# A change to a kernel

A Trainium2 kernel in raw Bass. Each change is traced through the code before it is run; then its result is given, and at the end why.

## The inputs

From the reference program:

~~~python
D_MODEL = 2048
BATCH = 1
SEQ = 256
DEPTH = 1
DILATED_GROUPS = ((128, 1), (512, 4), (2048, 16))
N_ATTN_GROUPS = len(DILATED_GROUPS)
HEADS_PER_GROUP = 4
HEAD_DIM = 128
N_ATTN_HEADS = N_ATTN_GROUPS * HEADS_PER_GROUP
QKV_W = N_ATTN_HEADS * HEAD_DIM
ATTN_OUT = HEADS_PER_GROUP * HEAD_DIM
REL_BUCKETS = 32
REL_MAX_DIST = 2048
D_INNER = 2 * D_MODEL
SSM_HEAD_DIM = 64
SSM_HEADS = D_INNER // SSM_HEAD_DIM
SSM_GROUPS = 8
HEADS_PER_SSM_GROUP = SSM_HEADS // SSM_GROUPS
D_STATE = 128
CONV_K = 4
CHUNK = 128
CONV_DIM = D_INNER + 2 * SSM_GROUPS * D_STATE
D_FF = ((8 * D_MODEL // 3 + 255) // 256) * 256
SPLITS = (QKV_W, QKV_W, QKV_W, D_INNER, CONV_DIM, SSM_HEADS, D_MODEL, D_MODEL)
N_IN = sum(SPLITS)
EPS = 1e-6
BRANCH_WIDTH = D_MODEL // 2
N_BRANCH = 3
PLE_DIM = 256
NORM_EPS = 1e-6
LRU_BLOCK = 64
LRU_BLOCKS = BRANCH_WIDTH // LRU_BLOCK
CONV_WIDTH = 4
LRU_C = 8.0
NSA_HEADS = BRANCH_WIDTH // HEAD_DIM
NSA_KV_HEADS = 2
CMP_BLOCK = 32
CMP_STRIDE = 16
def setup_inputs(seed=0):
    out = dict(first_inputs(seed))
    for name, value in second_inputs(seed + 1).items():
        if name != "x":
            out[name + "_2"] = value
    return out
def setup_inputs(seed=0):
    import zlib
    import numpy as np
    out = dict(_drawn_inputs(seed))
    spreads = {}
    factors = {'b_mod': 3.621,
     'conv_b': 8.0,
     'd_skip': 4.404,
     'ssm_norm_w': 3.161,
     'conv_b_2': 2.744,
     'lru_ba_2': 52.161,
     'lru_bx_2': 22.084,
     'cmp_pos_2': 8.0,
     'nsa_q_gain_2': 8.0,
     'nsa_k_gain_2': 8.0,
     'fox_q_gain_2': 8.0,
     'fox_k_gain_2': 8.0}
    for name, (base, spread) in spreads.items():
        noise = np.random.default_rng([zlib.crc32(name.encode()), seed]).standard_normal(out[name].shape)
        drawn = base * np.exp(spread * noise) if base else spread * noise
        out[name] = jnp.asarray(drawn.astype(out[name].dtype))
    for name, factor in factors.items():
        out[name] = (out[name] * factor).astype(out[name].dtype)
    return out
~~~

## The kernel

This version passes the check below. Parts that the changes do not touch are left out, as marked.

~~~python
from contextlib import ExitStack
import numpy as np
import concourse.bass as bass
from concourse import mybir
F32 = mybir.dt.float32
F32R = mybir.dt.float32r
ALU = mybir.AluOpType
ACT = mybir.ActivationFunctionType
AX = mybir.AxisListType
P = 128
S = 256
D = 2048
DT = D // P
EPS = 1e-6
# ... lines 15 to 28 left out
C0, E0 = {}, {}
_c = _e = 0
for _n, _k, _r in PHASES:
    C0[_n], E0[_n] = _c, _e
# ... lines 33 to 49 left out
def one(i):
    return slice(i, i + 1)
def span(i, n):
    return slice(i, i + n)
def wide(i, n):
    return slice(i * n, i * n + n)
def first_and_second_block(nc, w16, w11, wm, cst_d, onehot, xt, pt, wab, cw2, out):
    ctx = ExitStack()
    with ctx:
        BASE = 16512
        CSTB = BASE + 98304
        W = CSTB + 9216
        def sb(name, shape, offset, dt=F32):
            return nc.alloc_sbuf_tensor_at(name, shape, dt, offset=offset)
        def sem(name):
            return ctx.enter_context(nc.semaphore(name))
        raw = sb("raw", [P, 4, 16, P], BASE)
        wlo = sb("wlo", [P, 4, 16, P], BASE, F32R)
        whi = sb("whi", [P, 4, 16, P], BASE + 32768, F32R)
        act2 = sb("act2", [P, DT, 2, S], BASE + 65536, F32R)
        act_hi, act_lo = act2[:, :, 0, :], act2[:, :, 1, :]
        cst = sb("cst", [P, NCST], CSTB)
        ones = sb("ones", [P, P], CSTB + 5376)
        modT = sb("modT", [P, 96], CSTB + 5888)
# ... lines 74 to 77 left out
        gain2 = sb("gain2", [P, DT], CSTB + 7616)
# ... lines 79 to 85 left out
        spl = sb("spl", [P, 8], CSTB + 7936)
        rstd = sb("rstd", [P, S], CSTB + 8192)
        def C(name, a=0, n=1):
            return cst[:, CO[name] + a:CO[name] + a + n]
        def Cd(name, a):
            return cst[:, CO[name] + a:CO[name] + a + 1]
# ... lines 92 to 124 left out
        accS = sb("accS", [P, DT, S], W + 32768)
# ... lines 126 to 139 left out
        mg2 = sb("mg2", [P, DT, 2, S], W + 59392, F32R)
        mg_hi, mg_lo = mg2[:, :, 0, :], mg2[:, :, 1, :]
# ... lines 142 to 154 stand in the diff
        accM = sb("accM", [P, DT, S], W + 16384)
        yb2 = sb("yb2", [P, 8, 2, S], W + 32768, F32R)
        yb_hi, yb_lo = yb2[:, :, 0, :], yb2[:, :, 1, :]
        R2 = W + 49152
        stat = sb("stat", [P, 6, S], R2)
        tm2 = sb("tm2", [P, 4, S], W + 98304)
        t3 = sb("t3", [P, 2, S], W + 102400)
        uc = sb("uc", [P, 8, S], R2 + 20480)
        gl = sb("gl", [P, 8, S], W + 16384)
        lw = sb("lw", [P, 4, S], R2 + 32768)
        lt = sb("lt", [P, 4, S], W + 8192)
# ... lines 166 to 172 stand in the diff
        cn = sb("cn", [P, 2, 8], CSTB + 7488)
# ... lines 174 to 197 left out
        accp = ctx.enter_context(nc.psum_tensor("accp", [P, 2, 512], F32))
        pw = ctx.enter_context(nc.psum_tensor("pw", [P, 6, 512], F32))
        x1_d = nc.dram_tensor("x1_d", [P, DT * S], F32, kind="Internal").ap()
        ac_d = nc.dram_tensor("ac_d", [SG, 8 * S], F32, kind="Internal").ap()
        x1f_d = nc.dram_tensor("x1f_d", [P, DT * S], F32, kind="Internal").ap()
# ... lines 203 to 205 left out
        bw_d = nc.dram_tensor("bw_d", [4, P, 3 * 512], F32, kind="Internal").ap()
        raw_in = [sem(f"raw_in{i}") for i in range(4)]
        hi_done = sem("hi_done")
        lo_done = sem("lo_done")
        used = sem("used")
        evac = sem("evac")
        summed = sem("summed")
        shaped = sem("shaped")
        post = sem("post")
        cst_in = sem("cst_in")
        x_in = sem("x_in")
# ... lines 217 to 221 left out
        quarter = sem("quarter")
        quarter_hi = sem("quarter_hi")
        quarter_lo = sem("quarter_lo")
# ... lines 225 to 228 left out
        mod_ok = sem("mod_ok")
        rq, rm, rv, rs = sem("rms_squares"), sem("rms_sum"), sem("rms_recip"), sem("rms_root")
        acts_ok = sem("acts_ok")
# ... lines 232 to 246 left out
        y_sc, y_h = sem("y_scaled"), sem("y_high")
# ... lines 248 to 254 stand in the diff
        uc_ok, wab_in, lru_mm, lru_g, lru_l, lru_e, lru_w, lru_q, lru_y = (sem("lru_" + n) for n in (
# ... lines 256 to 273 left out
        B2, _b = {}, 0
# ... lines 275 to 284 left out
        CLOSED = [n for n, b in enumerate(BATCH) if b[0] >= 2]
# ... lines 286 to 309 stand in the diff
            return (summed if by_dve else evac), count
        MORDER = [0, 4, 1, 5, 2, 6, 3, 7] + list(range(8, 24))
        MSTAGES = [(0, 12, mraw_a, 4), (12, 15, mraw_b, 4), (15, 18, mraw_b, 4), (18, 20, mraw_w, 2), (20, 24, mraw_c, 2)]
# ... lines 313 to 319 stand in the diff
        MDVE = {c - 2: ms for c, ms in MPIECE.items()}
# ... lines 321 to 394 left out
        def _(pe):
            def chunk(c, e, rhs, nk=16, start=True, stop=True, after=None):
                if start:
                    pe.wait_ge(*out_of(after or e - 1))
                pe.wait_ge(lo_done, c + 1)
                for k in range(nk):
                    x2 = rhs(k)
                    wh, wl = whi[:, c % 4, k, :], wlo[:, c % 4, k, :]
                    first, last = start and k == 0, stop and k == nk - 1
                    mm = product(acc_of(e), wh, wl, x2, first, last, WIDE[e])
                    if k == 7 or k == nk - 1:
                        mm.then_inc(used, 1)
# ... lines 407 to 419 left out
            def acts(k):
                return act2[:, k]
            def quarters(s):
# ... lines 423 to 425 left out
                for i in range(4):
                    acc = QACC[4 * g + i]
                    for k in range(4):
                        wh, wl = whi[:, c % 4, 4 * i + k, :], wlo[:, c % 4, 4 * i + k, :]
                        first, last = q == 0 and k == 0 and i % 2 == 0, q == 3 and k == 3
                        pe.matmul(acc, wh, act_hi[:, 4 * q + k, :], start=first, stop=False, skip_group_check=True)
                        pe.matmul(acc, wh, act_lo[:, 4 * q + k, :], start=False, stop=False, skip_group_check=True)
# ... lines 433 to 440 stand in the diff
                        if q == 0:
                            pe.wait_ge(lo_done, c + i + 1)
                        for k in range(4 * q, 4 * q + 4):
                            wh, wl = whi[:, (c + i) % 4, k, :], wlo[:, (c + i) % 4, k, :]
                            acc = acc_of(e + i)
# ... lines 446 to 466 left out
            def rms_summed(n, cols, src=ssum[:, :, :].rearrange("p a n -> p (a n)")):
                pe.wait_ge(rq, n)
                pe.matmul(pw[:, 4, 0:cols], ones[:, :], src[:, 0:cols], start=True, stop=True).then_inc(rm, 1)
# ... lines 470 to 682 left out
            for c in range(4):
                pe.wait_ge(lo_done, C0["ap"] + c + 1)
                for h in range(2):
                    e = E0["ap"] + 2 * c + h
                    pe.wait_ge(*out_of(e - 1))
                    for m in range(2):
                        for k in range(4):
                            kk, s2 = 8 * h + 4 * m + k, (C0["ap"] + c) % 4
                            acc = accp[:, e % 2, m * S:(m + 1) * S]
                            mm = product(acc, whi[:, s2, kk, :], wlo[:, s2, kk, :], att2[:, k], k == 0, k == 3, False)
                    mm.then_inc(used, 1)
            eight("ga", acts)
# ... lines 695 to 704 stand in the diff
# ... lines 705 to 712 left out
# ... lines 713 to 719 stand in the diff
                    if j in then:
                        then[j]()
            def branch_chunk(ph, n):
# ... lines 723 to 726 left out
                def rhs(k):
                    if n == 2 and ph == "a" and k == 0:
                        pe.wait_ge(acts_ok, 7)
                    if n == 2 and ph == "b" and k == 0:
                        pe.wait_ge(yb_ok, 8)
                    if n == 2 and ph == "c":
# ... lines 733 to 741 stand in the diff
# ... lines 742 to 751 left out
            def head_sum(n, cols=512):
# ... lines 753 to 755 left out
                src = hq_[:, n % 2, :] if cols == 512 else kcs[:, 0, :]
# ... lines 757 to 893 left out
        def _(act):
            def hi(c):
                if c >= CHUNKS:
                    return
                act.wait_ge(raw_in[c % 4], c // 4 * 16 + 16)
                if c >= 4:
                    act.wait_ge(used, 2 * (c - 4) + 2)
                k = KFO if C0["fo"] <= c < C0["lx"] else 16
                act.activation(whi[:, c % 4, 0:k, :], raw[:, c % 4, 0:k, :], ACT.Copy).then_inc(hi_done, 1)
            def split_hi(c):
                hi(c + 1)
            def take(c, e, out, func=ACT.Copy, n=S, rows=P, **kw):
                act.wait_ge(used, 2 * (c + SHARED[e]) + 2)
                bank, half = REGION[e]
                act.activation(out, accp[0:rows, bank, half * S:half * S + n], func, **kw).then_inc(evac, 1)
            def root(n, o, v):
                act.wait_ge(rv, n)
                act.activation(o, v, ACT.Sqrt).then_inc(rs, 1)
# ... lines 912 to 916 left out
            act.activation(sqX[:, 8:16, :], xT[:, 8:16, :], ACT.Square).then_inc(e_sq, 1)
            for n in range(2):
                act.activation(nudge[:, n:n + 1], C("c", n, 1), ACT.Copy).then_inc(silu_d, 1)
            act.activation(nudge[:, 2:3], C("c"), ACT.Copy).then_inc(s0_ev, 1)
# ... lines 921 to 927 stand in the diff
            hi(0)
            hi(1)
            def embed_take(c, h):
                act.wait_ge(used, 2 * (C0["ple"] + c) + h + 1)
# ... lines 932 to 1076 left out
            def shape(e, buf, func, **kw):
                act.wait_ge(*out_of(e + 1))
                act.activation(buf, buf, func, **kw).then_inc(shaped, 1)
# ... lines 1080 to 1091 left out
            for c in range(4):
                split_hi(C0["ap"] + c + 1)
                for h in range(2):
                    act.wait_ge(used, 2 * (C0["ap"] + c) + h + 1)
                    act.activation(accA[:, 4 * c + 2 * h:4 * c + 2 * h + 2, :],
                                   accp[:, (E0["ap"] + 2 * c + h) % 2, :].rearrange("p (m n) -> p m n", m=2),
                                   ACT.Copy).then_inc(evac, 1)
            act.wait_ge(used, 2 * C0["ga"])
# ... lines 1100 to 1105 stand in the diff
                if i in (1, 2):
                    act.wait_ge(gs_used, 4 * i)
                    gs_load(i + 1)
                for j in range(4 * i, 4 * i + 4):
                    split_hi(C0["ga"] + j + 1)
# ... lines 1111 to 1168 stand in the diff
                    m = n // 3 * 2 + n % 3
                    if m >= 4:
                        act.wait_ge(*out_of(E0["br" + ph] + (m - 4) // 2 * 4 + 2 + m % 2 + 1))
# ... lines 1172 to 1175 left out
                    take(C0["br" + ph] + n, E0["br" + ph] + n // 3 * 4 + n % 3, tm2[:, m % 4, :], ACT.Sigmoid,
                         bias=C("b2", B2["mg" + ph] + m))
            def gate_take(ph, t):
                split_hi(C0[ph] + t + 1)
                done = 8 if ph == "fg" else 0
                if t == 0:
                    act.wait_ge(*out_of(E0["brb" if ph == "fg" else "bra"] + 32))
                if t >= 4:
                    act.wait_ge(yb_ok, done + t - 3)
# ... lines 1185 to 1191 stand in the diff
                    c, e = C0["lg"] + 4 * i + j, E0["lg"] + 4 * i + j
# ... lines 1193 to 1196 left out
                    if j == 1:
                        act.wait_ge(lru_l, i + 1)
                        if i:
# ... lines 1200 to 1208 stand in the diff
                        if not i:
                            act.dma_start(wabs[:, :, :, :], wab[:, 4:8]).then_inc(wab_in, 16)
                        for t in range(4):
# ... lines 1212 to 1217 stand in the diff
            act.wait_ge(spx, 2)
            act.activation(sft[32:40, 1, :], sft[32:40, 0, :], ACT.Exp, scale=-1.0).then_inc(spe, 1)
            act.wait_ge(*out_of(E0["bf"] + 1))
# ... lines 1221 to 1303 left out
                branch_take("b", n)
# ... lines 1305 to 1311 stand in the diff
            act.dma_start(eT[:, :, :].rearrange("p k n -> p (k n)"), e_d).then_inc(e_in, 16)
# ... lines 1313 to 1323 left out
        def _(dve):
            def lo(c):
                if c >= CHUNKS:
                    return
                dve.wait_ge(hi_done, c + 1)
                k = KFO if C0["fo"] <= c < C0["lx"] else 16
                dve.tensor_tensor(wlo[:, c % 4, 0:k, :], raw[:, c % 4, 0:k, :],
                                  whi[:, c % 4, 0:k, :].bitcast(F32), ALU.subtract).then_inc(lo_done, 1)
            def split_lo(c):
                lo(c + 1)
# ... lines 1334 to 1336 left out
            def add_scaled(c, e, out, scale):
                dve.wait_ge(used, 2 * c + 2)
                dve.scalar_tensor_tensor(out, accp[:, e % 2, 0:S], scale, out, ALU.mult, ALU.add)
                dve.drain()
                return dve.scalar_tensor_tensor(out, accp[:, e % 2, S:2 * S], scale, out, ALU.mult, ALU.add).then_inc(summed, 1)
# ... lines 1342 to 1350 left out
            def rms_root(n, ss, v, width, r=None, sems=None):
                r = rstd[:, :] if r is None else r
                sm, sv, sr, tmp, rec = sems
                dve.wait_ge(sm[0], sm[1])
                dve.tensor_scalar(v, ss, 1.0 / width, EPS, ALU.mult, ALU.add)
                dve.drain()
                dve.reciprocal(rec, v).then_inc(sv, 1)
                dve.wait_ge(sr[0], sr[1])
                newton(r, v, tmp)
            def newton(r, v, tmp):
                dve.tensor_tensor(tmp, r, r, ALU.mult)
                dve.drain()
                dve.tensor_tensor(tmp, tmp, v, ALU.mult)
                dve.drain()
                dve.tensor_scalar(tmp, tmp, -0.5, 1.5, ALU.mult, ALU.add)
                dve.drain()
                dve.tensor_tensor(r, r, tmp, ALU.mult)
                dve.drain()
# ... lines 1369 to 1408 left out
            def ride(c):
                for m in MDVE.get(c, ()):
                    mod_piece(m)
                if c in MDONE:
                    mod_finish(MDONE[c])
# ... lines 1414 to 1444 left out
            def modulate(m, src, gain, norm, sh, sc):
                t = slice(4 * m, 4 * m + 4)
                dve.drain()
                dve.scalar_tensor_tensor(gain[:, t], modT[:, sc + 4 * m:sc + 4 * m + 4], 1.0, norm[:, t], ALU.add, ALU.mult)
                dve.drain()
                for k in range(4 * m, 4 * m + 4):
                    ins = dve.tensor_scalar(src[:, k, :], src[:, k, :], gain[:, k:k + 1], modT[:, sh + k:sh + k + 1],
                                            ALU.mult, ALU.add)
                ins.then_inc(quarter, 1)
            def low_quarter(n, src):
                dve.wait_ge(quarter_hi, n + 1)
                t = slice(4 * (n % 4), 4 * (n % 4) + 4)
                dve.tensor_tensor(act_lo[:, t, :], src[:, t, :], act_hi[:, t, :].bitcast(F32), ALU.subtract).then_inc(quarter_lo, 1)
# ... lines 1458 to 1647 left out
            for h in range(2):
# ... lines 1649 to 1651 left out
                for j in range(16):
# ... lines 1653 to 1663 stand in the diff
# ... lines 1664 to 1671 left out
            def gate_a(m):
                dve.wait_ge(*out_of(E0["ga"] + m + 1))
# ... lines 1674 to 1680 stand in the diff
                c, e = C0["ga"] + j, E0["ga"] + j
                split_lo(c + 1)
                if j % 4 == 0:
                    dve.wait_ge(gs_in[j // 4 % 2], j // 8 * 16 + 16)
                dve.tensor_tensor(accS[:, j, :], accS[:, j, :], gsr[:, j % 8, :], ALU.mult).then_inc(gs_used, 1)
                ride(c)
                if j:
                    ins = gate_a(j - 1)
# ... lines 1689 to 1765 stand in the diff
            dve.tensor_scalar(v3, pw[:, 4, 0:S], 1.0 / D, EPS, ALU.mult, ALU.add)
            dve.tensor_scalar(w, pw[:, 4, S:2 * S], 1.0 / D, None, ALU.mult)
            dve.drain()
# ... lines 1769 to 1813 stand in the diff
                dve.drain().then_inc(lru_l, 1)
                split_lo(C0["lg"] + 4 * i + 2)
# ... lines 1816 to 1823 stand in the diff
                dve.scalar_tensor_tensor(lw[:, :, :], lt[:, :, :], 2.0, lw[:, :, :], ALU.mult, ALU.mult).then_inc(lru_w, 1)
                dve.tensor_tensor(li[:, :, :], li[:, :, :], uc[:, 4 * i:4 * i + 4, :], ALU.mult)
                dve.wait_ge(lru_q, i + 1)
# ... lines 1827 to 1993 left out
            for t in range(8):
                split_lo(C0["fg"] + t + 1)
                gated("fg", fx, t)
# ... lines 1997 to 2003 stand in the diff
            dve.drain().then_inc(acts_ok, 1)
# ... lines 2005 to 2081 left out
    b2 = f("b_in_2")[0]
# ... lines 2083 to 2100 left out
    chunks += [tiles(w2[:, o2["lx"]]), tiles(w2[:, o2["lg"]]),
               tiles(gates(w2)), tiles(w2[:, o2["q"]]), tiles(w2[:, o2["kv"]]), hidden, merged(0),
               tiles(w2[:, o2["ng"]]), tiles(w2[:, o2["fx"]]), merged(1),
               tiles(w2[:, o2["fg"]]), merged(2),
               tiles(f("w_out_2")[0]),
               tiles(f("w_ple_gate_2")[0])]
# ... lines 2107 to 2116 left out
    put("n2", per_tile(f("norm2_w")[0]))
    put("fin", per_tile(f("final_norm_w")))
# ... lines 2119 to 2128 left out
    put("b2", per_tile(np.concatenate(order)))
# ... lines 2130 to 2135 left out
    for name, src in (("gnq", "nsa_q_gain_2"), ("gnk", "nsa_k_gain_2"), ("gfq", "fox_q_gain_2"), ("gfk", "fox_k_gain_2")):
        put(name, f(src)[0][:, None])
    put("ln2", per_tile(f("ln_gain_2")[0]))
# ... lines 2139 to 2155 left out
def kernel(**inputs):
# ... lines 2157 to 2162 left out
    args = [nc.dram_tensor(k, arrays[k].shape, _mybir.dt.float32, kind="ExternalInput").ap() for k in _NAMES]
    args.append(nc.dram_tensor("out_dram", (P, DT * S), _mybir.dt.float32, kind="ExternalOutput").ap())
# ... lines 2165 to 2168 left out
~~~

## The check

Each version is built for the chip and then run in the instruction-level simulator with its race detector on. The run must end, and the outputs must be finite and agree with the reference within bounds. A version can fail by a data race, a semaphore race, a deadlock, NaN or inf, wrong values, a read of memory that it has not written, or a refusal by the build. The simulator fills memory that was never written with NaN and refuses most reads of bytes that still belong to an earlier tile. The race detector takes semaphore waits and drains, with what follows from them, as order. Queue order serves between TensorE's matmuls and transposes, except in the row-tile case below; on another engine it does not order a compute instruction's write after an earlier compute instruction's read, whatever the distance. It also counts as data races, when nothing orders them, two engines on one PSUM bank and 32-partition quadrant, reads included; two matmuls from different row tiles of one tiling mode into one bank and quadrant; and two Pool instructions in which different Q7 cores both read or both write the same 16 partitions, the cores being counted from each operand's start partition. A wait on an engine's compute instruction covers its earlier compute instructions. Most reads of SBUF or PSUM bytes last written under another tensor's name are refused, padding included.

## Change 1, to the kernel above

~~~diff
--- before.py
+++ after.py
@@ -142,13 +142,17 @@
         tm = sb("tm", [P, 4, S], W + 92160)
         t2 = sb("t2", [P, 2, S], W + 96256)
         x1 = sb("x1", [P, DT, S], W + 32768)
-        xq = sb("xq", [P, DT, S], W)
-        sq1 = sb("sq1", [P, DT, S], W + 16384)
+        SW = S + 2
+        uh2 = [sb(f"uh2_{n}", [P, 8, SW], W + o, F32R) for n, o in enumerate((16512, 0))]
+        ul2 = [sb(f"ul2_{n}", [P, 8, S], W + o, F32R) for n, o in enumerate((49152, 8256))]
+        xq = sb("xq", [P, 3, S], W + 24768)
+        sqw = sb("sqw", [P, 2, S], W + 27840)
+        nx = sb("nx", [P, 8, S], W + 59392)
         hid2 = sb("hid2", [P, FF_T, 2, S], W, F32R)
         hid_hi, hid_lo = hid2[:, :, 0, :], hid2[:, :, 1, :]
         tf = sb("tf", [P, 4, S], W + 90112)
         hf = sb("hf", [P, 2, S], W + 94208)
-        x1r = sb("x1r", [P, DT, S], BASE + 81920)
+        xr = sb("xr", [P, 4, S], W + 98304)
         ssum = sb("ssum", [P, 2, S], W + 96256)
         x2T = sb("x2T", [P, DT, S], W + 49152)
         root3 = sb("root3", [P, S], W + 12288)
@@ -166,7 +170,7 @@
         LR, LI = ([sb(f"{n}{i}", [P, 4, S], W + o + (24576 if i else 0)) for i in range(2)] for n, o in (("lr", 0), ("li", 4096)))
         la = sb("la", [P, 4, S], W + 98304)
         wabs = sb("wabs", [P, 4, 2, P], R2 + 36864)
-        ub2 = sb("ub2", [P, 2, 259], R2 + 40960)
+        ub2 = sb("ub2", [P, 4, 259], W)
         lcon = sb("lcon", [P, 6, 8], CSTB + 7968)
         zf = sb("zf", [P, S], CSTB + 6272)
         gn = sb("gn", [P, 2, 24], CSTB + 7296)
@@ -248,7 +252,10 @@
         y_mm, y_ev, sq_ok = sem("y_mm"), sem("y_ev"), sem("sq_ok")
         ssq_mm, ssq_v, ssq_r, grp = sem("ssq_mm"), sem("ssq_v"), sem("ssq_r"), sem("grp_done")
         gs_st, gs_in = sem("gs_st"), [sem("gs_in0"), sem("gs_in1")]
-        x1_st, x1_in = sem("x1_st"), sem("x1_in")
+        x1_st, x2_in = sem("x1_st"), sem("x2_in")
+        x1_q = [sem(f"x1_quarter{n}") for n in range(4)]
+        x1_in = [sem(f"x1_in{n}") for n in range(4)]
+        accs_free, u_hi, u_lo, lead_q = sem("accs_free"), sem("unnormed_high"), sem("unnormed_low"), sem("lead_quarter")
         mg_ok, hid_ok, m2_ok, x1_ok, gs_used, x1f_st = (sem(n) for n in ("mg_ok", "hid_ok", "m2_ok", "x1_ok", "gs_used", "x1f_st"))
         pad_ok = sem("pad_ok")
         out_ok, out_st = sem("out_ok"), sem("out_st")
@@ -286,24 +293,30 @@
         UNITS = [(j, q) for j in range(4) for q in (1, 0)]
         GS = [[3 + 2 * u, 4 + 2 * u] if u < 5 else [8 + u] for u in range(8)]
         SUMS = ("qkv", "dt", "sp0", "sp1", "wo", "fi", "fo", "w2", "pg")
-        TRIPLES = ("lx", "fi")
+        LEADS = ("lx", "fi")
         FREED, WIDE, REGION, SHARED, _n = [], [], [], [], {True: 0, False: 0}
         for name, _, r in PHASES:
             for i in range(r):
-                triple = name in TRIPLES and i < 3
-                by_dve = name in SUMS and not triple or name[:2] == "br" and i % 4 >= 2
+                lead, t = name in LEADS and i < 4, i - 4 if name in LEADS and 4 <= i < 7 else None
+                triple = t is not None
+                by_dve = lead or name in SUMS or name[:2] == "br" and i % 4 >= 2
                 _n[by_dve] += 1
                 e = len(FREED)
-                REGION.append((2, 0) if name in ("sp0", "sp1") and i == 2 else ((e + 1) % 2 if triple and i == 0 else E0[name] % 2 if triple else e % 2, 1 if triple and i == 2 else 0))
-                SHARED.append(1 if triple and i == 1 else 0)
-                WIDE.append(name in SUMS and not triple)
+                if lead or name in ("sp0", "sp1") and i == 2:
+                    REGION.append((2 + i, 0))
+                elif triple:
+                    REGION.append(((e + 1) % 2 if t == 0 else E0[name] % 2, 1 if t == 2 else 0))
+                else:
+                    REGION.append((e % 2, 0))
+                SHARED.append(1 if t == 1 else 0)
+                WIDE.append(name in SUMS and not triple and not lead)
                 FREED.append((by_dve, _n[by_dve]))
         QBANKS = (pw[:, 1, :], pw[:, 2, :], accp[:, 0, :], accp[:, 1, :], pw[:, 3, :], pw[:, 4, :])
         QACC = [b[:, wide(h, S)] for b in QBANKS for h in range(2)]
         def acc_of(e):
             bank, half = REGION[e]
-            if bank == 2:
-                return pw[:, 2, :]
+            if bank >= 2:
+                return pw[:, bank - 2, :]
             return accp[:, bank, :] if WIDE[e] else accp[:, bank, half * S:half * S + S]
         def out_of(n):
             by_dve, count = FREED[n - 1]
@@ -313,7 +326,7 @@
         MACC = {n: (macc, macp)[n % 2] for n in range(24)}
         MPIECE = {}
         for n0, c0, k, per in ((8, C0["qkv"] + 2, 16, 1.4), (12, C0["sp0"] + 4, 12, 1), (15, C0["sp1"] + 4, 12, 1), (18, C0["ga"] + 2, 4, 3),
-                               (19, C0["wo"] + 2, 4, 2), (20, C0["fi"] + 4, 16, 4)):
+                               (19, C0["wo"] + 2, 4, 2), (20, C0["fi"] + 10, 16, 4)):
             for i in range(k):
                 MPIECE.setdefault(c0 + int(i * per), []).append(int(4 * n0) + i)
         MWAIT = {C0["sp0"] + 3: (grp, 5), C0["sp1"] + 3: (grp, 9), C0["fi"] + 3: (used, 2 * C0["fi"])}
@@ -433,8 +446,25 @@
                         mm = pe.matmul(acc, wl, act_hi[:, 4 * q + k, :], start=False, stop=last, skip_group_check=True)
                 if s:
                     mm.then_inc(used, 2)
-            def triple(c, e, n):
-                pe.wait_ge(*out_of(e))
+            def leads(c, e, ready, hi, lo, n, rms, quarters_of=None):
+                for i in range(4):
+                    acc = acc_of(e + i)
+                    pe.wait_ge(lo_done, c + i + 1)
+                    for k in range(16):
+                        if i == 0 and k in (0, 15):
+                            pe.wait_ge(u_lo, ready + (16 if k else 15))
+                        if i == 0 and k == 12:
+                            rms()
+                        wh, wl = whi[:, (c + i) % 4, k, :], wlo[:, (c + i) % 4, k, :]
+                        pe.matmul(acc[:, 0:n], wh, hi(k), start=k == 0, stop=False, skip_group_check=True)
+                        pe.matmul(acc[:, 0:S], wh, lo(k), start=False, stop=False, skip_group_check=True)
+                        mm = pe.matmul(acc[:, 0:n], wl, hi(k), start=False, stop=k == 15, skip_group_check=True)
+                        if k in (7, 15):
+                            mm.then_inc(used, 1)
+                        elif quarters_of == i and k in (3, 11):
+                            mm.then_inc(lead_q, 1)
+            def triple(c, e, n, after):
+                pe.wait_ge(*out_of(after))
                 for q in range(4):
                     pe.wait_ge(quarter_lo, 4 * n + q + 1)
                     for i in range(3):
@@ -695,10 +725,11 @@
             merged = lambda k: mg2[:, k]
             pe.wait_ge(mg_ok, 1)
             eight("wo", merged, late(merged, 15, acts_ok, 2))
-            rms_summed(2, S)
-            triple(C0["fi"], E0["fi"], 1)
-            for c in range(C0["fi"] + 3, C0["fo"]):
-                chunk(c, E0["fi"] + c - C0["fi"], acts, after=E0["fi"] + 1 if c == C0["fi"] + 3 else None)
+            leads(C0["fi"], E0["fi"], 0, lambda k: uh2[k // 8][:, k % 8, :], lambda k: ul2[k // 8][:, k % 8, :], SW,
+                  lambda: rms_summed(2, S))
+            triple(C0["fi"] + 4, E0["fi"] + 4, 1, E0["fi"])
+            for c in range(C0["fi"] + 7, C0["fo"]):
+                chunk(c, E0["fi"] + c - C0["fi"], acts, after=E0["fi"] + 5 if c == C0["fi"] + 7 else None)
                 if c in MSUM:
                     mod_block(MSUM[c])
             def down(i):
@@ -713,7 +744,6 @@
             down(0)
             for i in range(1, 8):
                 down(i)
-            rms_summed(3, 2 * S)
             def sixteen(ph, rhs=acts, first=None, then={}):
                 for j in range(16):
                     chunk(C0[ph] + j, E0[ph] + j, first if first and j == 0 else rhs)
@@ -733,9 +763,10 @@
                         pe.wait_ge(yb_ok, 8 + k + 1)
                     return yb2[:, k]
                 halves(c, e, rhs, 8)
-            triple(C0["lx"], E0["lx"], 2)
-            for j in range(3, 8):
-                chunk(C0["lx"] + j, E0["lx"] + j, acts, after=E0["lx"] + 1 if j == 3 else None)
+            leads(C0["lx"], E0["lx"], 16, lambda k: act_hi[:, k, :], lambda k: act_lo[:, k, :], S,
+                  lambda: rms_summed(3, 2 * S), quarters_of=3)
+            triple(C0["lx"] + 4, E0["lx"] + 4, 2, E0["lx"])
+            chunk(C0["lx"] + 7, E0["lx"] + 7, acts, after=E0["lx"] + 5)
             for i in range(2):
                 chunk(C0["lg"] + 4 * i, E0["lg"] + 4 * i, acts)
                 pe.wait_ge(uc_ok, 1)
@@ -921,7 +952,7 @@
             def hi_quarter(n, src):
                 act.wait_ge(quarter, n + 1)
                 t = slice(4 * (n % 4), 4 * (n % 4) + 4)
-                act.activation(act_hi[:, t, :], src[:, t, :], ACT.Copy).then_inc(quarter_hi, 1)
+                act.activation(act_hi[:, t, :], src[:, t, :] if src is not nx else nx[:, wide(n % 2, 4), :], ACT.Copy).then_inc(quarter_hi, 1)
             def mod_copy(n):
                 act.wait_ge(mod_used, 4 * n + 4)
                 act.activation(MACC[n][:, :], pw[:, 0, :], ACT.Copy).then_inc(macc_ok, 1)
@@ -1100,6 +1131,9 @@
             def gs_load(n):
                 act.dma_start(gsr[:, n % 2 * 4:n % 2 * 4 + 4, :].rearrange("p k n -> p (k n)"),
                               gs_d[:, n * 4 * S:(n + 1) * 4 * S]).then_inc(gs_in[n % 2], 16)
+            def x1_load(n):
+                act.wait_ge(accs_free, 4 * n + 4)
+                act.dma_start(x1[:, wide(n, 4), :], xt[:, wide(n, 4), :]).then_inc(x1_q[n], 16)
             gs_load(0)
             gs_load(1)
             for i in range(4):
@@ -1111,58 +1145,69 @@
                     if j >= 4:
                         act.wait_ge(tm_free, j - 3)
                     take(C0["ga"] + j, E0["ga"] + j, tm[:, j % 4, :], ACT.Sigmoid)
-            act.wait_ge(acts_ok, 2)
-            act.dma_start(x1[:, :, :], xt).then_inc(x_in, 16)
+                    if j in (6, 10, 14):
+                        x1_load(j // 4 - 1)
+            x1_load(3)
+            def unnormed(j):
+                act.wait_ge(*out_of(E0["wo"] + j + 1))
+                act.activation(sqw[:, j % 2, :], x1[:, j, :], ACT.Square)
+                act.activation(uh2[j // 8][:, j % 8, 0:S], x1[:, j, :], ACT.Copy, scale=gain2[:, one(j)]).then_inc(u_hi, 1)
             for j in range(16):
                 split_hi(C0["wo"] + j + 1)
+                if j:
+                    unnormed(j - 1)
             hi(C0["fi"] + 2)
+            unnormed(15)
             warm_root()
             act.wait_ge(x1_ok, 1)
             act.dma_start(x1_d, x1[:, :, :].rearrange("p k n -> p (k n)")).then_inc(x1_st, 16)
+            hi(C0["fi"] + 3)
             root(2, rstd[:, :], xq[:, 0, :])
-            hi(C0["fi"] + 3)
             for n in range(4, 8):
-                hi_quarter(n, sq1)
-            act.wait_ge(acts_ok, 3)
+                if n < 7:
+                    hi(C0["fi"] + n)
+                hi_quarter(n, nx)
+            hi(C0["fi"] + 7)
             for j in range(2 * FF_T):
-                if j >= 3:
+                if j >= 6:
                     split_hi(C0["fi"] + j + 1)
-                if j < 3:
-                    take(C0["fi"] + j, E0["fi"] + j, tf[:, j, :])
-                if j == 1:
-                    hi(C0["fi"] + 4)
                 if j % 2 == 0:
-                    shape(E0["fi"] + j, tf[:, j % 4, :], ACT.Silu)
-            act.wait_ge(acts_ok, 4)
-            act.wait_ge(used, 2 * C0["fo"])
+                    if j < 4:
+                        shape(E0["fi"] + j, tf[:, j, :], ACT.Silu, bias=spl[:, 1 + j:2 + j])
+                    else:
+                        shape(E0["fi"] + j, tf[:, j % 4, :], ACT.Silu)
+            def x1_tile(n):
+                if n >= 4:
+                    act.wait_ge(u_lo, 16 + n - 3)
+                    act.wait_ge(x1f_st, 16 * (n - 3))
+                act.dma_start(xr[:, n % 4, :], x1_d[:, wide(n, S)]).then_inc(x1_in[n % 4], 16)
+            def out_tile(n):
+                act.wait_ge(*out_of(E0["fo"] + n + 1))
+                act.activation(act_hi[:, n, :], xr[:, n % 4, :], ACT.Copy, scale=lcon[:, n // 8, n % 8:n % 8 + 1]).then_inc(u_hi, 1)
+                act.dma_start(x1f_d[:, wide(n, S)], xr[:, n % 4, :]).then_inc(x1f_st, 16)
+            act.wait_ge(mod_ok, 24)
             act.wait_ge(x1_st, 16)
-            act.dma_start(x1r[:, :, :].rearrange("p k n -> p (k n)"), x1_d).then_inc(x1_in, 16)
-            for i in range(0, 8):
-                for m in range(2):
-                    for q in range(4):
-                        c = C0["fo"] + 4 * m + q + 8 * i
-                        split_hi(c + 1)
+            x1_tile(0)
+            x1_tile(1)
+            for n in range(16):
+                if n < 14:
+                    x1_tile(n + 2)
+                for q in range(4):
+                    split_hi(C0["fo"] + 4 * n + q + 1)
+                    if n and q == 0:
+                        out_tile(n - 1)
+            out_tile(15)
             hi(C0["lx"] + 2)
-            act.wait_ge(rq, 3)
-            act.dma_start(x1f_d, x1r[:, :, :].rearrange("p k n -> p (k n)")).then_inc(x1f_st, 16)
             warm_root()
+            hi(C0["lx"] + 3)
             root(3, rstd[:, :], stat[:, 2, :])
-            root(4, root3[:, :], stat[:, 3, :])
-            hi(C0["lx"] + 3)
+            hi(C0["lx"] + 4)
+            hi(C0["lx"] + 5)
             for n in range(8, 12):
-                if n == 10:
-                    act.wait_ge(x1f_st, 16)
                 hi_quarter(n, accM)
-            def biased(ph, n, dst, func):
-                for i in range(0, n):
-                    for j in range(4):
-                        c, e = C0[ph] + j + 4 * i, E0[ph] + j + 4 * i
-                        if j + 4 * i >= 3:
-                            split_hi(c + 1)
-                        act.wait_ge(post, max(1, j + 4 * i))
-                        take(c, e, dst(i, j), func, bias=Cd("b2", i * 4 + (B2[ph] + j)))
-                        if (i, j) == (0, 1):
-                            split_hi(c + 2)
+                if n == 8:
+                    hi(C0["lx"] + 6)
+            hi(C0["lx"] + 7)
             def branch_take(ph, n):
                 split_hi(C0["br" + ph] + n + 1)
                 if n % 3 < 2:
@@ -1185,7 +1230,13 @@
                 take(C0[ph] + t, E0[ph] + t, tm2[:, t % 4, :], ACT.Silu, bias=C("b2", B2[ph] + t))
             act.wait_ge(pad_ok, 1)
             act.dma_start(wabs[:, :, :, :], wab[:, 0:4]).then_inc(wab_in, 16)
-            biased("lx", 2, lambda i, j: ub2[:, j % 2, 3:259], ACT.Identity)
+            for j in range(4, 8):
+                if j >= 6:
+                    split_hi(C0["lx"] + j + 1)
+                act.wait_ge(post, j - 2)
+                take(C0["lx"] + j, E0["lx"] + j, ub2[:, j % 4, 3:259], ACT.Identity, bias=Cd("b2", B2["lx"] + j))
+                if j == 6:
+                    root(4, root3[:, :], stat[:, 3, :])
             for i in range(2):
                 lr, li = LR[i], LI[i]
                 for j in range(4):
@@ -1200,9 +1251,6 @@
                             act.wait_ge(lru_y, 1)
                         act.activation(lt[:, :, :], lr[:, :, :], ACT.Tanh)
                         act.activation(la[:, :, :], lr[:, :, :], ACT.Exp, scale=-1.0).then_inc(lru_e, 1)
-                    if j == 2:
-                        act.wait_ge(lru_w, i + 1)
-                        act.activation(lw[:, :, :], lw[:, :, :], ACT.Sqrt).then_inc(lru_q, 1)
                     take(c, e, gl[:, 4 * i + j, :], ACT.Silu, bias=C("b2", B2["lg"] + 4 * i + j))
                     if j == 0:
                         act.wait_ge(lru_mm, i + 1)
@@ -1212,6 +1260,9 @@
                             act.activation(lr[:, t, :], pw[:, t, 0:S], ACT.Sigmoid, bias=C("ba", 4 * i + t))
                             ins = act.activation(li[:, t, :], pw[:, t, S:2 * S], ACT.Sigmoid, bias=C("bx", 4 * i + t))
                         ins.then_inc(lru_g, 1)
+                    if j == 3:
+                        act.wait_ge(lru_w, i + 1)
+                        act.activation(lw[:, :, :], lw[:, :, :], ACT.Sqrt).then_inc(lru_q, 1)
             c, e = C0["bf"], E0["bf"]
             take(c, e, zf[:, :], ACT.Identity, bias=C("b2", B2["bf"]))
             split_hi(c + 2)
@@ -1305,7 +1356,8 @@
             for t in range(8):
                 gate_take("fg", t)
             act.wait_ge(yb_ok, 16)
-            act.dma_start(x2T[:, :, :].rearrange("p k n -> p (k n)"), x1f_d).then_inc(x1_in, 16)
+            act.wait_ge(x1f_st, 256)
+            act.dma_start(x2T[:, :, :].rearrange("p k n -> p (k n)"), x1f_d).then_inc(x2_in, 16)
             for n in range(24):
                 branch_take("c", n)
             act.wait_ge(acts_ok, 8)
@@ -1653,11 +1705,11 @@
                     c, e = C0[f"sp{h}"] + j, E0[f"sp{h}"] + j
                     if j != 1:
                         lo(c + (2 if j else 3))
-                    ride(c)
                     if h == 0:
                         add(c, e, accS[:, j, :])
                     else:
                         add_onto(c, e, accS[:, j, :])
+                    ride(c)
                 if h == 0:
                     for n in range(2):
                         dve.memset(ub[:, n, 0:3], 0.0)
@@ -1674,7 +1726,7 @@
                 o = t2[:, m % 2, :]
                 dve.tensor_tensor(o, accA[:, m, :], tm[:, m % 4, :], ALU.mult).then_inc(tm_free, 1)
                 dve.drain()
-                dve.tensor_tensor(o, o, accS[:, m, :], ALU.add)
+                dve.tensor_tensor(o, o, accS[:, m, :], ALU.add).then_inc(accs_free, 1)
                 dve.drain()
                 return pair(mg_hi[:, m, :], mg_lo[:, m, :], o)
             for j in range(16):
@@ -1689,77 +1741,139 @@
             ins.then_inc(mg_ok, 1)
             gate_a(15)
             dve.drain().then_inc(acts_ok, 1)
-            dve.wait_ge(x_in, 32)
+            def scale_shift(h, t):
+                dve.scalar_tensor_tensor(gain2[:, t], modT[:, 64 + t.start:64 + t.stop], 1.0, C("n2", t.start, t.stop - t.start), ALU.add, ALU.mult)
+                if h is None:
+                    return
+                sh = modT[:, 48 + 8 * h:56 + 8 * h].rearrange("p (k a) -> p k a", a=1)
+                dve.tensor_copy(uh2[h][:, :, S:S + 1], sh)
+                dve.drain()
+                dve.tensor_tensor(uh2[h][:, :, S + 1:S + 2], sh, uh2[h][:, :, S:S + 1].bitcast(F32), ALU.subtract)
+            def unnormed_low(j):
+                dve.wait_ge(u_hi, j + 1)
+                dve.tensor_tensor(ssum[:, 0, :], ssum[:, 0, :], sqw[:, j % 2, :], ALU.add)
+                return dve.scalar_tensor_tensor(ul2[j // 8][:, j % 8, :], x1[:, j, :], gain2[:, one(j)],
+                                                uh2[j // 8][:, j % 8, 0:S].bitcast(F32), ALU.mult, ALU.subtract).then_inc(u_lo, 1)
             dve.memset(ssum[:, :, :], 0.0)
+            scale_shift(0, slice(0, 8))
+            scale_shift(None, slice(8, 12))
             dve.drain()
             for j in range(16):
                 c, e = C0["wo"] + j, E0["wo"] + j
                 split_lo(c + 1)
+                if j % 4 == 0:
+                    dve.wait_ge(x1_q[j // 4], 16)
+                add_scaled(c, e, x1[:, j, :], modT[:, 32 + j:33 + j])
                 ride(c)
-                ins = add_scaled(c, e, x1[:, j, :], modT[:, 32 + j:33 + j])
-                dve.drain()
-                dve.tensor_tensor(sq1[:, 14, :], x1[:, j, :], x1[:, j, :], ALU.mult)
-                dve.drain()
-                dve.tensor_tensor(ssum[:, 0, :], ssum[:, 0, :], sq1[:, 14, :], ALU.add)
+                if j == 8:
+                    dve.drain()
+                    scale_shift(1, slice(12, 16))
+                    dve.drain()
+                if j:
+                    unnormed_low(j - 1)
+            dve.drain()
+            unnormed_low(15)
             dve.drain().then_inc(rq, 1)
             dve.drain().then_inc(x1_ok, 1)
             lo(C0["fi"] + 2)
-            rms_root(2, pw[:, 4, 0:S], xq[:, 1, :], D, sems=((rm, 2), rv, (rs, 2), xq[:, 2, :], xq[:, 0, :]))
+            v, tmp, rec = xq[:, 1, :], xq[:, 2, :], xq[:, 0, :]
+            dve.wait_ge(rm, 2)
+            dve.tensor_scalar(v, pw[:, 4, 0:S], 1.0 / D, EPS, ALU.mult, ALU.add)
+            dve.drain()
+            dve.reciprocal(rec, v).then_inc(rv, 1)
+            lo(C0["fi"] + 3)
+            dve.wait_ge(rs, 2)
+            newton(rstd[:, :], v, tmp)
             wide_rstd = rstd[:, :].rearrange("p (a n) -> p a n", a=1).to_broadcast([P, 4, S])
-            for m in range(4):
-                dve.tensor_tensor(sq1[:, 4 * m:4 * m + 4, :], x1[:, 4 * m:4 * m + 4, :], wide_rstd, ALU.mult)
-                modulate(m, sq1, gain2, C("n2", 0, 16), 48, 64)
-                if m:
-                    low_quarter(3 + m, sq1)
-            low_quarter(7, sq1)
-            lo(C0["fi"] + 3)
-            dve.wait_ge(x1_st, 16)
+            def normed_fi(m):
+                t = wide(m % 2, 4)
+                dve.tensor_tensor(nx[:, t, :], x1[:, wide(m, 4), :], wide_rstd, ALU.mult)
+                dve.drain()
+                for k in range(4):
+                    a = 4 * m + k
+                    ins = dve.tensor_scalar(nx[:, t.start + k, :], nx[:, t.start + k, :], gain2[:, one(a)], modT[:, 48 + a:49 + a],
+                                            ALU.mult, ALU.add)
+                ins.then_inc(quarter, 1)
+            def low_fi(m):
+                dve.wait_ge(quarter_hi, 5 + m)
+                dve.tensor_tensor(act_lo[:, wide(m, 4), :], nx[:, wide(m % 2, 4), :], act_hi[:, wide(m, 4), :].bitcast(F32),
+                                  ALU.subtract).then_inc(quarter_lo, 1)
+            normed_fi(0)
+            lo(C0["fi"] + 4)
+            low_fi(0)
+            normed_fi(1)
+            lo(C0["fi"] + 5)
+            low_fi(1)
+            lo(C0["fi"] + 6)
+            normed_fi(2)
+            low_fi(2)
+            normed_fi(3)
+            low_fi(3)
+            for j in range(4):
+                a = acc_of(E0["fi"] + j)
+                dve.wait_ge(used, 2 * (C0["fi"] + j) + 2)
+                dve.tensor_tensor(tf[:, j, :], a[:, 0:S], rstd[:, :], ALU.mult)
+                dve.tensor_reduce(spl[:, 1 + j:2 + j], a[:, S:S + 2], AX.X, ALU.add).then_inc(summed, 1)
             dve.drain().then_inc(acts_ok, 1)
             def hidden(f):
                 dve.wait_ge(shaped, SH0["fi"] + f + 1)
                 o = hf[:, f % 2, :]
                 dve.drain()
-                dve.tensor_tensor(o, tf[:, 2 * f % 4, :], tf[:, 2 * f % 4 + 1, :], ALU.mult)
+                if f < 2:
+                    dve.scalar_tensor_tensor(o, tf[:, 2 * f + 1, :], spl[:, 2 + 2 * f:3 + 2 * f], tf[:, 2 * f, :], ALU.add, ALU.mult)
+                else:
+                    dve.tensor_tensor(o, tf[:, 2 * f % 4, :], tf[:, 2 * f % 4 + 1, :], ALU.mult)
                 dve.drain()
                 dve.tensor_copy(hid_hi[:, f, :], o)
                 dve.drain()
                 return dve.tensor_tensor(hid_lo[:, f, :], o, hid_hi[:, f, :].bitcast(F32), ALU.subtract)
             for j in range(2 * FF_T):
                 c, e = C0["fi"] + j, E0["fi"] + j
-                if j == 1:
-                    lo(c + 3)
-                if j >= 3:
+                if j == 2:
+                    lo(C0["fi"] + 7)
+                if j == 24:
+                    dve.wait_ge(x1_st, 16)
+                if j >= 6:
                     split_lo(c + 1)
                 ride(c)
-                if j >= 3:
+                if j >= 7:
                     add(c, e, tf[:, j % 4, :])
-                elif j:
-                    dve.wait_ge(*out_of(e + 1))
+                elif j >= 4:
+                    bank, half = REGION[e]
+                    dve.wait_ge(used, 2 * (c + SHARED[e]) + 2)
+                    dve.tensor_copy(tf[:, j % 4, :], accp[:, bank, wide(half, S)]).then_inc(summed, 1)
                 if j % 2:
                     ins = hidden(j // 2)
                     if j == 2 * FF_T - 3:
                         ins.then_inc(hid_ok, 1)
             dve.drain().then_inc(acts_ok, 1)
-            dve.wait_ge(x1_in, 16)
             dve.memset(ssum[:, :, :], 0.0)
+            dve.tensor_tensor(lcon[:, 0:2, :].rearrange("p a k -> p (a k)"), C("fin", 0, 16), C("ln2", 0, 16), ALU.mult)
             dve.drain()
             sqt = hf[:, 0:1, :]
-            for i in range(0, 8):
-                for m in range(2):
-                    for q in range(4):
-                        c = C0["fo"] + 4 * m + q + 8 * i
-                        split_lo(c + 1)
-                    k = one(i * 2 + m)
-                    add_scaled(c, E0["fo"] + m + 2 * i, x1r[:, i * 2 + m, :], modT[:, 80 + i * 2 + m:81 + i * 2 + m])
-                    dve.drain()
-                    fin = Cd("fin", i * 2 + m)
-                    dve.tensor_tensor(sqt, x1r[:, k, :], x1r[:, k, :], ALU.mult)
-                    dve.drain()
-                    dve.tensor_tensor(ssum[:, 0:1, :], ssum[:, 0:1, :], sqt, ALU.add)
-                    dve.tensor_scalar(sqt, sqt, fin, None, ALU.mult)
-                    dve.drain()
-                    dve.scalar_tensor_tensor(ssum[:, 1:2, :], sqt, fin, ssum[:, 1:2, :], ALU.mult, ALU.add)
+            def tile_low(n):
+                dve.wait_ge(u_hi, 17 + n)
+                dve.scalar_tensor_tensor(act_lo[:, n, :], xr[:, n % 4, :], lcon[:, n // 8, n % 8:n % 8 + 1],
+                                         act_hi[:, n, :].bitcast(F32), ALU.mult, ALU.subtract).then_inc(u_lo, 1)
+            for n in range(16):
+                for q in range(4):
+                    c = C0["fo"] + 4 * n + q
+                    split_lo(c + 1)
+                    if n and q == 1:
+                        tile_low(n - 1)
+                k = one(n % 4)
+                dve.wait_ge(x1_in[n % 4], 16 * (n // 4) + 16)
+                add_scaled(c, E0["fo"] + n, xr[:, n % 4, :], modT[:, 80 + n:81 + n])
+                dve.drain()
+                fin = Cd("fin", n)
+                dve.tensor_tensor(sqt, xr[:, k, :], xr[:, k, :], ALU.mult)
+                dve.drain()
+                dve.tensor_tensor(ssum[:, 0:1, :], ssum[:, 0:1, :], sqt, ALU.add)
+                dve.tensor_scalar(sqt, sqt, fin, None, ALU.mult)
+                dve.drain()
+                dve.scalar_tensor_tensor(ssum[:, 1:2, :], sqt, fin, ssum[:, 1:2, :], ALU.mult, ALU.add)
             dve.drain().then_inc(rq, 1)
+            tile_low(15)
             lo(C0["lx"] + 2)
             v3, w, rec, rec3, tmp = (stat[:, k, :] for k in range(5))
             dve.wait_ge(rm, 3)
@@ -1769,45 +1883,69 @@
             dve.scalar_tensor_tensor(w, v3, EPS, w, ALU.mult, ALU.add)
             dve.drain()
             dve.reciprocal(rec, w).then_inc(rv, 1)
-            dve.reciprocal(rec3, v3).then_inc(rv, 1)
-            dve.tensor_tensor(lcon[:, 0:2, :].rearrange("p a k -> p (a k)"), C("fin", 0, 16), C("ln2", 0, 16), ALU.mult)
+            lo(C0["lx"] + 3)
             dve.wait_ge(rs, 3)
             newton(rstd[:, :], w, tmp)
+            ins = dve.memset(ub2[:, :, 0:3], 0.0)
+            dve.drain().then_inc(pad_ok, 1)
+            def lead_out(j):
+                dve.wait_ge(used, 2 * (C0["lx"] + j) + 2)
+                u = ub2[:, j, 3:259]
+                dve.tensor_tensor(u, acc_of(E0["lx"] + j)[:, 0:S], rstd[:, :], ALU.mult).then_inc(summed, 1)
+                dve.drain()
+                dve.tensor_scalar(u, u, Cd("b2", B2["lx"] + j), None, ALU.add)
+            def joined(m):
+                if m % 2:
+                    dve.wait_ge(used, 2 * (C0["lx"] + 3) + m // 2 + 1)
+                else:
+                    dve.wait_ge(lead_q, m // 2 + 1)
+                t = wide(m, 4)
+                dve.tensor_tensor(accM[:, t, :], act_hi[:, t, :].bitcast(F32), act_lo[:, t, :].bitcast(F32), ALU.add)
             def normed(m):
-                for k in range(4 * m, 4 * m + 4):
-                    ins = dve.scalar_tensor_tensor(accM[:, k, :], x1r[:, k, :], lcon[:, k // 8, k % 8:k % 8 + 1], rstd[:, :], ALU.mult, ALU.mult)
-                ins.then_inc(quarter, 1)
+                dve.drain()
+                t = wide(m, 4)
+                dve.tensor_tensor(accM[:, t, :], accM[:, t, :], wide_rstd, ALU.mult).then_inc(quarter, 1)
+            lo(C0["lx"] + 4)
+            lead_out(0)
+            lo(C0["lx"] + 5)
+            joined(0)
             normed(0)
-            for m in range(1, 4):
-                normed(m)
-                low_quarter(7 + m, accM)
-            low_quarter(11, accM)
-            lo(C0["lx"] + 3)
-            dve.wait_ge(rs, 4)
-            newton(root3[:, :], v3, tmp)
+            for m in range(4):
+                if m < 3:
+                    joined(m + 1)
+                low_quarter(8 + m, accM)
+                if m < 3:
+                    normed(m + 1)
+                if m == 0:
+                    lo(C0["lx"] + 6)
             for _ in range(2):
                 dve.drain().then_inc(acts_ok, 1)
-            for n in range(2):
-                ins = dve.memset(ub2[:, n, 0:3], 0.0)
-            dve.drain().then_inc(pad_ok, 1)
+            for j in range(1, 4):
+                lead_out(j)
+            lo(C0["lx"] + 7)
             def conv2(t):
-                u, o = ub2[:, t % 2:t % 2 + 1, :], uc[:, one(t), :]
+                u, o = ub2[:, t % 4:t % 4 + 1, :], uc[:, one(t), :]
                 dve.tensor_scalar(o, u[:, :, 0:S], Cd("cw2", t * 4), Cd("cb2", t), ALU.mult, ALU.add)
                 for k in range(1, 4):
                     dve.drain()
                     ins = dve.scalar_tensor_tensor(o, u[:, :, k:k + S], Cd("cw2", t * 4 + k), o, ALU.mult, ALU.add)
                 ins.then_inc(post, 1)
+            dve.drain()
             for j in range(8):
-                if j == 1:
-                    lo(C0["lx"] + 4)
-                if j >= 3:
+                if j == 4:
+                    dve.reciprocal(rec3, v3).then_inc(rv, 1)
+                if j >= 6:
                     split_lo(C0["lx"] + j + 1)
-                dve.wait_ge(*out_of(E0["lx"] + j + 1))
+                if j >= 4:
+                    dve.wait_ge(*out_of(E0["lx"] + j + 1))
                 conv2(j)
             dve.drain().then_inc(uc_ok, 1)
             split_lo(C0["lg"] + 1)
             for i in range(2):
                 lr, li = LR[i], LI[i]
+                if i == 0:
+                    dve.wait_ge(rs, 4)
+                    newton(root3[:, :], v3, tmp)
                 dve.wait_ge(lru_g, i + 1)
                 for t in range(4):
                     dve.tensor_scalar(lr[:, t, :], lr[:, t, :], lcon[:, 5, 4 * i + t:4 * i + t + 1], None, ALU.mult)
@@ -1816,8 +1954,8 @@
                 dve.wait_ge(lru_e, i + 1)
                 dve.tensor_scalar(lw[:, :, :], lt[:, :, :], 1.0, None, ALU.add)
                 dve.drain()
+                split_lo(C0["lg"] + 4 * i + 3)
                 dve.reciprocal(lw[:, 0:2, :], lw[:, 0:2, :])
-                split_lo(C0["lg"] + 4 * i + 3)
                 split_lo(C0["lg"] + 4 * i + 4)
                 dve.reciprocal(lw[:, 2:4, :], lw[:, 2:4, :])
                 dve.drain()
@@ -1997,7 +2135,7 @@
             for n in range(24):
                 branch_post("c", n)
                 if n == 2:
-                    dve.wait_ge(x1_in, 32)
+                    dve.wait_ge(x2_in, 16)
                 if n % 3 == 2:
                     for k in range(n // 3 * 2, n // 3 * 2 + 2):
                         dve.scalar_tensor_tensor(x2T[:, k, :], x2T[:, k, :], C("fin", k), root3[:, :], ALU.mult, ALU.mult)
~~~

### Trace

1. Diff in order.
   - Layout: `uh2`, `ul2`, `xq`, `sqw` and `nx` under W; `xr` at W+98304 replaces `x1r`; `ub2` moves to W.
   - Semaphores: `x1_q`, `x1_in[4]`, `accs_free`, `u_hi`, `u_lo`, `lead_q`, `x2_in`.
   - Regions: leads in pw banks 0-3, triples moved to i=4..6, mod pieces from fi+10.
   - PE: `leads`, later `triple`, `rms_summed` inside lead 0.
   - ACT: `x1_load`, `unnormed`, `x1_tile`, `out_tile`; the `x1f_st` wait at n==10 and `biased` removed; the Sqrt moved to j==3.
   - DVE: `ride` after the adds, `scale_shift`, `unnormed_low`, `normed_fi`, `tile_low`, `lead_out`, `joined`, `conv2` with four slots.

2. Bytes relative to W. `uh2[1]` is 0..8256, `ul2[1]` 8256..16448, `uh2[0]` 16512..24768, `xq` ..27840, `sqw` ..29888, `x1` 32768..49152, `ul2[0]` 49152..57344, `nx` 59392..67584. These are disjoint. `xr` is 98304..102400, and W+102400 = 226432, below 229376.

3. Can `x1_load` overwrite live `accS`? It waits `accs_free` for 4n+4, raised by the add that reads `accS[:, m]`. Load 0 (j=6) needs gate_a(3), which DVE runs at its j=4. Load 3 needs gate_a(15), whose take ACT has issued. `x1_q[n]` gates each quarter's use, so both directions are ordered.

4. The wo loop. `unnormed(j)` waits for add_scaled(j). That add follows unnormed_low(j-2), so reusing `sqw[:, j%2]` is covered. `ssum` updates are separated by the drain in `add_scaled`, and by an explicit drain before j=15. `scale_shift(1, 12..16)` needs blocks 14, 15 and 19. Pieces 76..79 ride at wo+0, 2, 4, 6, but the `MDONE` lines are left out, as are the `mraw_w` addresses; nothing is charged there.

5. Lead 0 of fi waits u_lo 15 at k=0, rq 2 at k=12 and u_lo 16 at k=15. DVE and ACT reach those without lead 0. The 258-column product fits one bank (1032 bytes), with start only at k=0. Column S holds the rounded shift and S+1 its remainder; `tensor_reduce` adds them into `spl[1..4]`, and `hidden` and `shape` read 2+2f and 1+j, matching. Whether the left-out lines keep `spl` live is not visible.

6. Splitting order in fi. ACT does hi 2, 3, 4, q4, 5, q5, 6, q6, q7, 7; the loop continues at fi+8 for j=6. DVE does lo 2, 3, 4, 5, 6, then 7 at j==2, then fi+8 at j=6. hi(fi+4) needs only lead 0. No cycle.

7. `nx` halves: normed_fi(2) rewrites half 0. ACT's read is closed by quarter_hi 5 in low_fi(0), DVE's own read by the drain in normed_fi(1). normed_fi(3) is closed likewise by quarter_hi 6 and normed_fi(2)'s drain.

8. Triple banks in fi: t=0 uses (E0+1)%2, t=1 and 2 share E0%2. `SHARED` makes t=1's reader wait for t=2's matmuls. Chunk 7 waits out_of(E0+5), which frees t=0; chunk 8 waits for t=2. For lx the same indices apply with ACT as reader. `hidden(0)` overwrites `uh2[1]` only after DVE waited for all four leads. `x1` bytes start at f=16 (j=33), after the x1_st wait at j==24.

9. The fo ring, slot n%4. x1_tile(m) waits u_lo 16+m-3, so tile_low(m-4) has read, and x1f_st 16(m-3). It is issued at loop n=m-2, when stores 0..m-4 are out. That is m-3 stores, so the count is exact and no later store can fill it. For m=4 one store, 16; for m=15 twelve stores, 192. ACT's own read is ordered through u_hi into tile_low. The stores of the ring are waited for up to tile 11.

10. Who waits for stores 12..15? After x1_tile(15) asks for 192, out_tile(12) to out_tile(15) each issue `act.dma_start(x1f_d[:, wide(n, S)], xr[:, n % 4, :]).then_inc(x1f_st, 16)`. The next printed wait is `act.wait_ge(x1f_st, 256)`, just before the x2T load in the fg phase. The old `if n == 10: act.wait_ge(x1f_st, 16)` is gone.

11. Is `xr` overwritten between those points? `la = sb("la", [P, 4, S], W + 98304)` is exactly the bytes of `xr`. In lg, i=0, j==1, ACT runs `act.activation(la[:, :, :], lr[:, :, :], ACT.Exp, scale=-1.0)`. It waits `lru_l` and `used` counts, all raised by compute work. The writer must be ordered after the DMA reads of all four slots.

12. Could an unseen line close it? An unchanged left-out line cannot wait for more than 16 on `x1f_st`, because the earlier program raised it only once, by 16. A wait for 16 says nothing about stores 12..15. The x1f_d consumer waits much later. The only other candidate is the `wabs` load issued afterwards from the same queue, whose `wab_in` leads to `lru_mm`. The Trainium skill's DMA page ("Two DMAs through the same engine are not ordered") names the completion semaphore as the ordering an author has, so the later load's semaphore is not accepted as the stores' completion. The ACT write is unordered against the DMA read.

13. Remaining lx code. Lead 0 waits u_lo 31 and 32; tile_low gives 32. `joined(m)` waits lead_q 1, used 2(lx+3)+1, lead_q 2, used 2(lx+3)+2, one per quarter of lead 3, so `act_hi` is not replaced early. `ub2` slot reuse waits post j-2, given by conv2(j-4), the last reader of the slot. At j=7 that is 5, given by conv2(3), which needs no take. root(4) waits rv 4, raised at DVE j==4. The Sqrt at j==3 waits for lru_w after take(3), and DVE's matching splits precede it.

14. Weighing: arithmetic, regions and waits close elsewhere, and no deadlock appears. The open access is `la` over `xr` while the last four `x1f_d` stores have no awaited completion. It exists on every schedule as an unordered pair, even if the stores usually finish long before. The forecast is a data race; the residual doubt is whether later DMA completion on the same queue is taken as order.

Verdict before the run: it fails with a data race (chance of passing: 27 in 100).

### Result

The version passed the check. It also gave the right result on a Trainium2 chip.

## Why change 1 passed

A near version failed with a data race:

~~~text
RaceCondition: Single-core race (core 0)
READ(ssum_129) without proper synchronization with prior op WRITE(ssum_129) which is DVE instruction #1271, but this READ is only synchronized with DVE instructions through #1270.
Prior Instruction I-31220 : DVE TensorTensor wait:S[unnormed_high]>=15 out=[dt.float32@ssum_129_set:[[512, 128], [1, 256]]] in=[dt.float32@ssum_129_set:[[512, 128], [1, 256]], dt.float32@sqw_123_set:[[512, 128], [1, 256]]] op=AluOpType.add 
[cut]
~~~

From that version to this one:

~~~diff
--- before.py
+++ after.py
@@ -1772,4 +1772,5 @@
                 if j:
                     unnormed_low(j - 1)
+            dve.drain()
             unnormed_low(15)
             dve.drain().then_inc(rq, 1)
~~~

The ssum recurrence in the wo phase is a place where this change could easily have broken. `unnormed_low(j)` does `ssum[:, 0, :] = ssum + sqw`, and the next call reads that result on the same engine. Inside the loop, `add_scaled` for the next tile has a `dve.drain()` between two such calls. After the loop, `unnormed_low(15)` follows `unnormed_low(14)` directly, and the added `dve.drain()` is the only thing that separates them.

The near version lacks that line. Its message names the prior write as the DVE TensorTensor waiting `S[unnormed_high]>=15`, which is `unnormed_low(14)`; the reader is likely the first add of `unnormed_low(15)`. That call's own wait, `u_hi` at 16, reaches back only to tile 15's `add_scaled`, issued before the write. This fits "only synchronized with DVE instructions through #1270".

The message reports missing synchronization, and the check takes drains and semaphore waits as order. The Trainium skill's Vector engine page adds that the flush after each op does not by itself make a same-engine read after write safe.

`la` over `xr` likely holds through a later DMA. The `wabs` load follows the last `x1f_d` stores on ACT's queue, and the Exp that writes `la` waits `lru_l`, which follows `lru_g` and `lru_mm`, whose matmuls need `wabs`.

The trace in hindsight. Step 12 went wrong. It said "the later load's semaphore is not accepted as the stores' completion", but the hazard was a write after the stores' reads of `xr`. The skill page it cited says that when a later descriptor on one engine and queue completes, an earlier one has finished reading, though not writing. Both transfers span 128 partitions, so by the page's rule each likely uses all 16 engines. That reading, applied to the chain step 12 had already traced, would have closed the suspicion. The pass agrees with it; which edge the checker used is not shown.

Step 11 called the Exp's waits "all raised by compute work". That holds for the instructions that raise them, since a DVE drain raises `lru_l`, but it leaves out that `lru_l` depends on `lru_g`, then `lru_mm`, then likely the `wabs` load.

Step 4 did find the drain before tile 15, the line that the near run shows to be necessary. Step 14 repeated step 12's error. The passing version still has no wait on `x1f_st` at 256 before `la` is written.

To carry over. When a loop-carried accumulation is peeled past its loop, check that a drain or covering wait still separates the last two updates. When a buffer is reused after a DMA only read it, check whether a later DMA on the same queue and the same engines has been awaited before calling it a race.
